# A change to a kernel

A Trainium2 kernel in Tile. Each change is traced through the code before it is run; then its result is given, and at the end why.

## The inputs

From the reference program:

~~~python
D_MODEL = 1024
BATCH = 1
SEQ = 256
DEPTH = 2
GRID_W = 64
CTX_LEN = 256
CHUNK = 64
N_MIXERS = 2
RET_HEADS = 4
RET_QK = D_MODEL
RET_V = 2 * D_MODEL
RET_DK = RET_QK // RET_HEADS
RET_DV = RET_V // RET_HEADS
RET_IN = 2 * RET_QK + 2 * RET_V
GLA_HEADS = 4
GLA_K = D_MODEL // 2
GLA_V = D_MODEL
GLA_DK = GLA_K // GLA_HEADS
GLA_DV = GLA_V // GLA_HEADS
GLA_GATE_RANK = 16
GLA_TAU = 16.0
GLA_IN = 2 * GLA_K + 2 * GLA_V + 2 * GLA_GATE_RANK
D_FF = ((8 * D_MODEL // 3 + 255) // 256) * 256
N_EXPERTS = 8
TOP_K = 2
D_FF_EXPERT = 7 * D_MODEL // 2
ROPE_BASE = 10000.0
EPS = 1e-6
N_RET = (DEPTH + 1) // 2
N_GLA = DEPTH // 2
kernel_name = 'hybrid_retention_gla_moe_prefix_dit'
_drawn_inputs = setup_inputs
def setup_inputs(seed: int = 0) -> dict:
    key = jax.random.key(seed)
    keys = iter(jax.random.split(key, 32))
    f32 = jnp.float32
    d = D_MODEL
    def nrm(shape, scale):
        return jax.random.normal(next(keys), shape, f32) * scale
    base_decay = jnp.log(-jnp.log1p(-(2.0 ** (-5.0 - jnp.arange(RET_HEADS, dtype=f32)))))
    return {
        'x': nrm((BATCH, SEQ, d), 1.0),
        'c': nrm((BATCH, d), 1.0),
        'ctx': nrm((BATCH, CTX_LEN, d), 1.0),
        'c_ctx': nrm((d,), 1.0),
        'ada_w': nrm((DEPTH, d, 6 * d), 0.5 * d ** -0.5),
        'ada_b': nrm((DEPTH, 6 * d), 0.02),
        'norm_mix_g': 1.0 + nrm((DEPTH, d), 0.02),
        'norm_ffn_g': 1.0 + nrm((DEPTH, d), 0.02),
        'final_g': 1.0 + nrm((d,), 0.02),
        'ret_w_in': nrm((N_RET, d, RET_IN), d ** -0.5),
        'ret_log_decay': base_decay[None, None, :] + nrm((N_RET, 2, RET_HEADS), 0.1),
        'ret_gn_w': 1.0 + nrm((N_RET, RET_V), 0.02),
        'ret_gn_b': nrm((N_RET, RET_V), 0.02),
        'ret_w_out': nrm((N_RET, RET_V, d), RET_V ** -0.5),
        'gla_w_in': nrm((N_GLA, d, GLA_IN), d ** -0.5),
        'gla_w_gate_up': nrm((N_GLA, 2, GLA_GATE_RANK, GLA_K), GLA_GATE_RANK ** -0.5),
        'gla_b_gate': nrm((N_GLA, 2, GLA_K), 0.1),
        'gla_norm_g': 1.0 + nrm((N_GLA, GLA_V), 0.02),
        'gla_w_out': nrm((N_GLA, GLA_V, d), GLA_V ** -0.5),
        'ffn_w_gate': nrm((N_RET, d, D_FF), d ** -0.5),
        'ffn_w_up': nrm((N_RET, d, D_FF), d ** -0.5),
        'ffn_w_down': nrm((N_RET, D_FF, d), D_FF ** -0.5),
        'moe_w_router': nrm((N_GLA, d, N_EXPERTS), d ** -0.5),
        'moe_w_gate': nrm((N_GLA, N_EXPERTS, d, D_FF_EXPERT), d ** -0.5),
        'moe_w_up': nrm((N_GLA, N_EXPERTS, d, D_FF_EXPERT), d ** -0.5),
        'moe_w_down': nrm((N_GLA, N_EXPERTS, D_FF_EXPERT, d), D_FF_EXPERT ** -0.5),
    }
def setup_inputs(seed=0):
    import zlib
    import numpy as np
    out = dict(_drawn_inputs(seed))
    spreads = {}
    factors = {'norm_mix_g': 3.826,
     'norm_ffn_g': 4.301,
     'final_g': 3.003,
     'ret_gn_w': 8.0,
     'ret_gn_b': 8.0,
     'gla_b_gate': 5.438,
     'gla_norm_g': 8.0}
    for name, (base, spread) in spreads.items():
        noise = np.random.default_rng([zlib.crc32(name.encode()), seed]).standard_normal(out[name].shape)
        drawn = base * np.exp(spread * noise) if base else spread * noise
        out[name] = jnp.asarray(drawn.astype(out[name].dtype))
    for name, factor in factors.items():
        out[name] = (out[name] * factor).astype(out[name].dtype)
    return out
~~~

## The kernel

This version passes the check below. Parts that the changes do not touch are left out, as marked.

~~~python
from contextlib import ExitStack
from itertools import chain, cycle
import concourse.bass as bass
import concourse.tile as tile
from concourse import mybir
from concourse._compat import with_exitstack
F32 = mybir.dt.float32
F32R = mybir.dt.float32r
AF = mybir.ActivationFunctionType
OP = mybir.AluOpType
P = 128
D = 1024
KT = D // P
NTOK = 512
DFF = 2816
EPS = 1e-6
BUFS = {"raw": 4, "wlo": 3, "whi": 3}
STREAMS = ((0, slice(256, 512)), (1, slice(0, 256)))
@with_exitstack
def tile_hybrid(ctx: ExitStack, tc: tile.TileContext, a, out):
    nc = tc.nc
    cp = ctx.enter_context(tc.tile_pool(name="cp", bufs=1))
    wp = ctx.enter_context(tc.tile_pool(name="wp", bufs=3))
    state = {"pieces": 2}
    def held(ends=None):
        order = ExitStack()
        for ins in state.get("hold", ()) if ends is None else ends:
            order.enter_context(tc.issue_after(ins))
        return order
    def slot(kind, dt=F32R):
# ... lines 31 to 40 left out
    def wraw(src, cuts=None):
        k = src.shape[1]
        v = slot("raw", F32)[:, :k * src.shape[2]].rearrange("p (k n) -> p k n", k=k)
        with held(state.get("queue", ())):
            for ns in cuts or (slice(0, src.shape[2]),):
                i = nc.sync.dma_start(v[:, :, ns], src[:, :, ns])
        if "queue" in state:
            state["queue"] = [i.ins]
        return v
    def wsplit(src, lo_engine=nc.vector, cuts=None):
        if state.get("ready"):
            return state["ready"].pop(0)
        raw = wraw(src, cuts)
        k, n = src.shape[1:]
        hi, lo = (slot(kind)[:, :k * n].rearrange("p (k n) -> p k n", k=k) for kind in ("whi", "wlo"))
        with held():
            step = k // state["pieces"]
            for ns in cuts or (slice(0, n),):
                for ks in (slice(i, i + step) for i in range(0, k, step)):
                    state["split"] = nc.scalar.copy(hi[:, ks, ns], raw[:, ks, ns])
                    lo_engine.tensor_tensor(lo[:, ks, ns], raw[:, ks, ns], hi[:, ks, ns].bitcast(F32), OP.subtract)
        return hi, lo
    def rows(w, r0, nr, c0, ncol):
        return w[r0:r0 + nr, c0:c0 + ncol].rearrange("(k p) n -> p k n", p=P)
    def mm3(ps, lh, ll, rh, rl, first, last):
        nc.tensor.matmul(ps, lh, rh, start=first, stop=False)
        nc.tensor.matmul(ps, lh, rl, start=False, stop=False)
        nc.tensor.matmul(ps, ll, rh, start=False, stop=last)
    tp = ctx.enter_context(tc.tile_pool(name="tp", bufs=3))
# ... lines 70 to 76 stand in the diff
    nc.vector.memset(vec, 0.0)
    nc.sync.dma_start(vec[0:8, :], a["c"].rearrange("o (r p) -> (o r) p", p=P))
    nc.scalar.dma_start(vec[8:16, :], a["c_ctx"].rearrange("(r p) -> r p", p=P))
    nc.sync.dma_start(base, a["k_base"])
    nc.sync.dma_start(tokens[0], a["ctx"][0].rearrange("(t p) n -> p t n", p=P))
    nc.sync.dma_start(tokens[1], a["x"][0].rearrange("(t p) n -> p t n", p=P))
    nc.scalar.dma_start(adab, a["ada_b"].rearrange("l (r p) -> (l r) p", p=P))
# ... lines 84 to 88 left out
    ld = cp.tile([P, 2, 4], F32, name="ld")
    nc.scalar.dma_start(ld, a["ret_log_decay"][0].unsqueeze(0).to_broadcast([P, 2, 4]))
    ident = base[:, 0:128]
    sel2 = base[:, 128:130]
    ones = cp.tile([P, P], F32, name="ones")
    nc.vector.memset(ones, 1.0)
    inv = cp.tile([P, 1], F32, name="inv")
    nc.vector.memset(inv, 1.0 / D)
    epsc = cp.tile([P, 1], F32, name="epsc")
    nc.vector.memset(epsc, EPS)
# ... lines 99 to 101 left out
    hh = ap.tile([P, KT, NTOK], F32R, name="hh")
    hl = ap.tile([P, KT, NTOK], F32R, tag="hl", name="hl")
    vecT = cp.tile([P, 128], F32, name="vecT")
    wrt = cp.tile([P, KT, 8], F32, name="wrt")
    adabT = cp.tile([P, 96], F32, name="adabT")
    cT = cp.tile([P, KT, 32], F32, name="cT")
    nc.vector.memset(cT, 0.0)
    mods = [cp.tile([P, 48, 2], F32, name=f"mod{i}") for i in range(2)]
    def new_ps(name="ps", bufs=None, tag="ps"):
        return state["pp"].tile([P, 512], F32, tag=tag, name=name, bufs=bufs or state["banks"])
    def gain(layer, which, base_col, A=None, ks=slice(0, KT)):
        A = A or cp.tile([P, KT, 2], F32, name=f"A{layer}{which}")
        n = ks.stop - ks.start
        g = vecT[:, base_col + ks.start:base_col + ks.stop].unsqueeze(2).to_broadcast([P, n, 2])
        sc = mods[layer][:, which * 24 + 8 + ks.start:which * 24 + 8 + ks.stop, :]
        nc.vector.scalar_tensor_tensor(A[:, ks, :], sc, 1.0, g, OP.add, OP.mult)
        return A
    def ada_raw(layer, c, hf):
        return wraw(rows(a["ada_w"][layer], hf * 512, 512, c * 512, 512))
    def ada_cols(layer, c0, n):
        ada_flush()
        ps = new_ps("psada")
        raw = wraw(rows(a["ada_w"][layer], 0, D, c0, n))
# ... lines 125 to 128 left out
    def ada_chunk(layer, c):
        ada_flush()
        ps = new_ps("psada")
# ... lines 132 to 137 left out
    def ada_end(layer, c0, n, ps):
        parts = []
        for i in range(0, n, 256):
            parts.append(tp.tile([P, 256], F32, tag="acc", name="part", bufs=2))
            nc.scalar.copy(parts[-1], ps[:, i:i + 256])
        def finish():
            ps2 = new_ps("psada2")
            r, k = c0 // 128, n // 128
            for m in range(k):
                nc.tensor.matmul(ps2[:, 2 * m:2 * m + 2], parts[m // 2][:, m % 2 * 128:m % 2 * 128 + 128], sel2, start=True, stop=True)
            b = adabT[:, layer * 48 + r:layer * 48 + r + k].unsqueeze(2).to_broadcast([P, k, 2])
            nc.vector.tensor_tensor(mods[layer][:, r:r + k, :],
                                    ps2[:, 0:2 * k].rearrange("p (m s) -> p m s", s=2), b, OP.add)
        state["ada"] = finish
    def ada_flush():
        if state.get("ada"):
            state.pop("ada")()
    class Norm:
        def __init__(self, layer, which, A, stream):
            self.layer, self.which, self.A, (self.s, self.sl) = layer, which, A, stream
        def square(self, kt):
            if kt == 0:
                self.acc = tp.tile([P, 256], F32, tag="acc", name="acc", bufs=2)
            sq = self.acc if kt == 0 else tp.tile([P, 256], F32, tag="half", name="sq")
            nc.scalar.activation(sq, xs[self.s][:, kt, :], AF.Square)
            if kt == KT - 1:
                self.sq = sq
# ... lines 165 to 175 stand in the diff
            nc.vector.tensor_scalar(m, mean, scale, EPS, OP.mult, OP.add)
            self.ends = [nc.scalar.activation(t, m, AF.Sqrt).ins]
            nc.vector.reciprocal(r, t)
            nc.vector.tensor_tensor(u, m, r, OP.mult)
            nc.vector.tensor_tensor(u, u, r, OP.mult)
            nc.vector.tensor_scalar(u, u, -0.5, 1.5, OP.mult, OP.add)
            nc.vector.tensor_tensor(r, r, u, OP.mult)
            dg = tp.tile([P, 256], F32, tag="half", name="dg")
            for i in range(2):
                i = nc.vector.tensor_scalar(dg[:, i * 128:i * 128 + 128], ident, r[:, i:i + 1], None, OP.mult)
            self.ends.append(i.ins)
            self.dg = dg
        def spread(self):
            ps = new_ps("psr")[:, 0:256]
            nc.tensor.matmul(ps, ones, self.dg, start=True, stop=True)
            self.r = tp.tile([P, 256], F32, tag="rstd", name="rstd", bufs=2)
            nc.scalar.copy(self.r, ps)
        def apply(self, *kts):
            s, sl = self.s, self.sl
            A = self.A() if callable(self.A) else self.A
            for kt in kts:
                tmp = tp.tile([P, 256], F32, tag="half", name="tmp")
                B = mods[self.layer][:, self.which * 24 + kt, s:s + 1]
                nc.vector.scalar_tensor_tensor(tmp, xs[s][:, kt, :], A[:, kt, s:s + 1], self.r, OP.mult, OP.mult)
                nc.scalar.activation(hh[:, kt, sl], tmp, AF.Identity, bias=B)
                nc.vector.scalar_tensor_tensor(hl[:, kt, sl], tmp, B, hh[:, kt, sl].bitcast(F32), OP.add, OP.subtract)
        def all(self):
            for kt in range(KT):
                self.square(kt)
# ... lines 205 to 207 left out
    class Boundary:
        def __init__(self, layer, which, base_col, order):
            A = []
            def get():
                if not A:
                    A.append(gain(layer, which, base_col))
                return A[0]
            self.order = order
            self.first, self.second = (Norm(layer, which, get, st) for st in order)
        def before(self, part, mt):
            if part == 0:
                self.first.square(mt)
            else:
                self.second.square(mt)
                if mt == 0:
                    self.first.stat()
                if mt == 2:
                    self.first.spread()
                if mt >= 3:
                    self.first.apply(mt - 3)
                if mt == KT - 1:
# ... lines 229 to 237 left out
    def add_gated(mt, ps, layer, which, streams, off=0):
        for s, sl in streams:
            g = mods[layer][:, which * 24 + 16 + mt, s:s + 1]
            i = nc.vector.scalar_tensor_tensor(xs[s][:, mt, :], ps[:, sl.start - off:sl.stop - off], g, xs[s][:, mt, :],
                                               OP.mult, OP.add)
            state["added"] = i.ins
    with ExitStack() as ph:
# ... lines 245 to 247 left out
        ps = new_ps("psv")
        nc.tensor.transpose(ps[:, :16], vec[0:16, :], ident[:16, :16])
# ... lines 250 to 252 left out
        for st, t in zip(STREAMS[::-1], tokens):
            ss = tp.tile([P, 2], F32, tag="ss", name="ss", bufs=2)
            for i in range(2):
                nc.scalar.activation(junk, t[:, i, :], AF.Square, accum_out=ss[:, i:i + 1])
            norms.append(Norm(0, 0, None, st))
            norms[-1].root(ss, 1.0 / D)
        for kt in range(KT):
            ps = new_ps("psx")
            for tt in range(4):
                src = tokens[tt // 2]
                nc.tensor.transpose(ps[:, tt * 128:(tt + 1) * 128], src[:, tt % 2, kt * 128:(kt + 1) * 128], ident)
            nc.scalar.copy(xs[1][:, kt, :], ps[:, 0:256])
            nc.vector.tensor_copy(xs[0][:, kt, :], ps[:, 256:512])
        lat, cx = STREAMS
        def vectors():
            ps = new_ps("psv2")
            nc.tensor.transpose(ps[:, 128:224], adab, ident[:96, :96])
# ... lines 270 to 272 left out
        A = cp.tile([P, KT, 2], F32, name="A00")
# ... lines 274 to 295 left out
    for _ in steps:
# ... lines 297 to 307 left out
def retention(tc, nc, a, env, new_ps, wsplit, wraw, rows, mm3, add_gated, ada_chunk):
    hh, hl, vecT, ident, cp, tp, epsc = (env[k] for k in ("hh", "hl", "vecT", "ident", "cp", "tp", "epsc"))
    w_in = a["ret_w_in"][0]
    w_out = a["ret_w_out"][0]
    with ExitStack() as ph:
        rp = ph.enter_context(tc.tile_pool(name="rp", bufs=1, reuse_waits="tile"))
# ... lines 314 to 319 left out
            e = [tp.tile([P, NTOK], F32, tag="sq", bufs=2, name=f"e{i}")[:, :384] for i in range(2)]
# ... lines 321 to 326 left out
            e = [tp.tile([P, NTOK], F32, tag="sq", bufs=2, name=f"x{i}")[:, :384] for i in range(2)]
# ... lines 328 to 340 left out
        def qk_proj(h):
            res = []
            for which, c0 in (("q", h * 256), ("k", 3072 + h * 256)):
                wh, wl = wsplit(rows(w_in, 0, D, c0, 256))
                th, tl = pair([2, NTOK], which)
                for dt in range(2):
# ... lines 347 to 351 left out
                    t = tp.tile([P, NTOK], F32, tag="sq", bufs=2, name="t")
                    t, sw = (t[:, i:i + 256].rearrange("p (r c) -> p r c", r=4) for i in (0, 256))
                    src = ps[:, 256:512].rearrange("p (r c) -> p r c", r=4)
# ... lines 355 to 374 left out
                    t = tp.tile([P, NTOK], F32, tag="sq", bufs=2, name="t")[:, 0:qs.stop - qs.start]
# ... lines 376 to 400 left out
        def pv(pc, pl, v):
            o = [rp.tile([P, 4, 256], F32, tag="o", name="o", bufs=2) for _ in range(2)]
            for tt in range(4):
                ps = new_ps()
                src = [[t[:, jt, tt * 128:tt * 128 + 128] for t in pc] + [jt] for jt in range(2)]
# ... lines 406 to 437 left out
        def gated(h, o, g):
            oh, ol = [], []
            for ft in range(4):
# ... lines 441 to 444 left out
                u = tp.tile([P, NTOK], F32, tag="sq", bufs=2, name="u")
# ... lines 446 to 448 left out
                oh.append(rp.tile([P, NTOK], F32R, tag="g", name="oh", bufs=4))
# ... lines 450 to 455 left out
        def out_proj(h, oh, ol):
            ws = [wsplit(rows(w_out, h * 512, 512, nh * 512, 512)) for nh in range(2)]
            parts = [STREAMS] if h < 3 else [STREAMS[1:], STREAMS[:1]]
            for n, part in enumerate(parts):
                cols = slice(min(sl.start for _, sl in part), max(sl.stop for _, sl in part))
# ... lines 461 to 479 left out
        for _ in steps:
# ... lines 481 to 511 left out
def ffn(tc, nc, a, env, new_ps, wsplit, rows, mm3, add_gated):
    ada_chunk = env["ada_chunk"]
    hh, hl, tp = (env[k] for k in ("hh", "hl", "tp"))
    wg, wu, wd = (a["ffn_w_" + n][0] for n in ("gate", "up", "down"))
    with ExitStack() as ph:
        fp = ph.enter_context(tc.tile_pool(name="fp", bufs=2, reuse_waits="tile"))
        nc.sync.dma_start(env["wrt"], a["moe_w_router"][0].rearrange("(k p) e -> p k e", p=P))
        def up(c):
            ws = [wsplit(rows(w, 0, D, c * 256, 256)) for w in (wg, wu)]
            ah = fp.tile([P, 2, NTOK], F32R, tag="ah", name="ah")
            al = fp.tile([P, 2, NTOK], F32R, tag="al", name="al")
            banks = [[new_ps(), new_ps()] for _ in range(2)]
            for part, cols in enumerate([slice(0, 256), slice(256, 512)] if c == 0 else [slice(0, 512)]):
                ts = [tp.tile([P, NTOK], F32, tag="sq", bufs=2, name="t")[:, cols] for _ in range(2)]
# ... lines 526 to 541 left out
        def down(cs, acts):
            ws = [wsplit(rows(wd, c * 256, 256, 0, D)) for c in cs]
            last = len(cs) > 1
            for n, part in enumerate([[st] for st in env["edge2"].order] if last else [STREAMS]):
                cols = slice(min(sl.start for _, sl in part), max(sl.stop for _, sl in part))
                for mt in range(KT):
# ... lines 548 to 550 left out
                    for ft in range(k):
                        wh, wl = ws[ft // 2]
                        ah, al = acts[ft // 2]
# ... lines 554 to 570 left out
def gla(tc, nc, a, env, new_ps, wsplit, rows, mm3, add_gated):
    hh, hl, tp, vecT, ident, epsc = (env[k] for k in ("hh", "hl", "tp", "vecT", "ident", "epsc"))
# ... lines 573 to 575 left out
    with ExitStack() as ph:
        gp = ph.enter_context(tc.tile_pool(name="gp", bufs=1, reuse_waits="tile"))
# ... lines 578 to 583 left out
        one = gp.tile([P, 256], F32, name="one")
        nc.gpsimd.memset(one, 1.0)
        rr = env["ap"].tile([P, KT, 256], F32, tag="x1", name="rr")
        slot = env["slot"]("raw", F32)
# ... lines 588 to 613 left out
        def k_proj(ws, dst, cols, after=None):
# ... lines 615 to 708 left out
        def v_proj(p, res):
            if p == 0:
                v0.append(gp.tile([P, 4, 512], F32, tag="v", name="v0"))
# ... lines 712 to 737 left out
        def pv(p, pd, po, pc, v):
            os = [t[:, 2 * p:2 * p + 2, :] for t in (q, kl)]
            ss = gc.tile([P, 4], F32, tag="ss", name="ss", bufs=2)
            for it in range(2):
                ps = new_ps()
                ts = slice(it * 128, it * 128 + 128)
                for h in range(2):
                    src = [(pc[:, h, jt, ts], jt) for jt in range(2)]
# ... lines 746 to 749 left out
                for h in range(2):
                    nc.scalar.copy(os[it][:, h, :], ps[:, h * 256:h * 256 + 256])
                    sq = tp.tile([P, 256], F32, tag="half", name="sq")
                    nc.scalar.activation(sq, ps[:, h * 256:h * 256 + 256], AF.Square,
                                         accum_out=ss[:, it * 2 + h:it * 2 + h + 1])
            return os, ss
        def normed(os, ss):
            t = gc.tile([P, 4], F32, tag="t4", name="t")
            r = gc.tile([P, 4], F32, tag="r4", name="r")
            u = gc.tile([P, 4], F32, tag="u4", name="u")
            nc.vector.tensor_scalar(ss, ss, 1.0 / 256.0, EPS, OP.mult, OP.add)
            with tc.issue_after(last[0]):
                nc.scalar.activation(t, ss, AF.Sqrt)
            nc.vector.reciprocal(r, t)
            nc.vector.tensor_tensor(u, ss, r, OP.mult)
            nc.vector.tensor_tensor(u, u, r, OP.mult)
            nc.vector.tensor_scalar(u, u, -0.5, 1.5, OP.mult, OP.add)
            nc.vector.tensor_tensor(r, r, u, OP.mult)
            for it in range(2):
                nc.vector.tensor_tensor(os[it], os[it], r[:, 2 * it:2 * it + 2].unsqueeze(2).to_broadcast([P, 2, 256]), OP.mult)
            return os
        def gated(p, o, r):
# ... lines 772 to 774 left out
            for h in range(2):
                ps = new_ps()
                u = tp.tile([P, NTOK], F32, tag="sq", bufs=2, name="u")
# ... lines 778 to 786 left out
                nc.scalar.copy(oh[:, 2 * h:2 * h + 2, :], uv)
                nc.vector.tensor_sub(ol[:, 2 * h:2 * h + 2, :], uv, oh[:, 2 * h:2 * h + 2, :].bitcast(F32))
            return oh, ol
        def out_weights(p):
            return [wsplit(rows(w_out, p * 512, 512, nh * 512, 512)) for nh in range(2)]
        def out_proj(ws, oh, ol, then=None):
            if then:
                then(-1)
            for mt in range(KT):
                ps = new_ps()
                ms = slice(mt % 4 * 128, mt % 4 * 128 + 128)
                wh, wl = ws[mt // 4]
                for ft in range(4):
                    mm3(ps[:, :256], wh[:, ft, ms], wl[:, ft, ms], oh[:, ft, :], ol[:, ft, :], ft == 0, ft == 3)
                add_gated(mt, ps, 1, 0, STREAMS[:1], off=256)
                if then:
                    then(mt)
                yield
        wk = [wsplit(rows(w_in, 0, D, 1536 + p * 256, 256)) for p in range(2)]
        run(k_proj(wk, kl, lat, env["edge2"].after))
        wa = env["wraw"](rows(w_in, 0, D, 3072, 32))
        wh = gp.tile([P, 2048], F32R, tag="v", name="wa")
        wh, wl = (wh[:, i:i + 768].rearrange("p (k c n) -> p k c n", k=KT, c=3) for i in (0, 768))
        wa = wa.unsqueeze(2).to_broadcast([P, KT, 3, 32])
        nc.scalar.copy(wh, wa)
# ... lines 812 to 814 left out
        aT = gp.tile([98, NTOK], F32R, name="aT")
        state = env["state"]
        state["hold"] = env["edge2"].second.ends
        with env["held"]():
            nc.scalar.copy(wuh, wup)
            nc.vector.scalar_tensor_tensor(wuh[64:98], wuh[64:98].bitcast(F32), env["base"][64:98, 130:131], wup[64:98],
                                           OP.mult, OP.add)
            for i in range(2):
                nc.scalar.copy(aT[96:98, i * 256:i * 256 + 256], one[96:98, :])
        def a_proj(cols):
            ps = new_ps()[0:96, 0:256]
            for kt in range(KT):
                mm3(ps, wh[:, kt, :], wl[:, kt, :], hh[:, kt, cols], hl[:, kt, cols], kt == 0, kt == KT - 1)
            nc.scalar.copy(aT[0:96, cols], ps)
            nc.vector.tensor_sub(aT[32:64, cols], ps[32:64, :], aT[32:64, cols].bitcast(F32))
# ... lines 830 to 833 left out
        state.pop("hold")
        run(k_proj(wk, kc, slice(0, 256)))
        a_proj(slice(0, 256))
        gc = ph.enter_context(tc.tile_pool(name="gc", bufs=1, reuse_waits="tile"))
        v, r, s0, s1, v0 = [], [], [], [], []
        def context_gates():
            gates(slice(0, 256), (0, 1))
# ... lines 841 to 844 left out
        o = pv(0, *s0, v[0])
        weave(chain(v_proj(1, v), r_proj(1, r)), level, 12, 8)
        g = [gated(0, normed(*o), r[0])]
        o = pv(1, *s1, v[1])
# ... lines 849 to 857 left out
        g.append(gated(1, normed(*o), r[1]))
# ... lines 859 to 861 left out
def moe(tc, nc, a, out, env, new_ps, wsplit, rows, mm3):
    hh, ap, tp, ident, mods = (env[k] for k in ("hh", "ap", "tp", "ident", "mods"))
    xT = env["xs"][0]
    wrt = env["wrt"]
    E, FE, FC = 8, 3584, 512
    NC = FE // FC
    lat = slice(256, 512)
    wg, wu, wd = (a["moe_w_" + n][0] for n in ("gate", "up", "down"))
    def sel(w, e):
        return w[e] if isinstance(e, int) else w[bass.ds(e, 1), :, :].rearrange("e k n -> (e k) n")
    with ExitStack() as ph:
        mp = ph.enter_context(tc.tile_pool(name="mp", bufs=1, reuse_waits="tile"))
        xp = ph.enter_context(tc.tile_pool(name="xp", bufs=2))
        env["state"]["more"] = {"raw": (mp, 3), "wlo": (mp, 0), "whi": (mp, 0)}
        km = mp.tile([P, 320], F32, name="km")
        xl = mp.tile([P, 2, D], F32, name="xl")
        g2b = mp.tile([P, D], F32, name="g2b")
        state = env["state"]
# ... lines 880 to 896 stand in the diff
            nc.vector.tensor_tensor(u, u, r, OP.mult)
            nc.vector.tensor_scalar(u, u, -0.5, 1.5, OP.mult, OP.add)
            nc.vector.tensor_tensor(r, r, u, OP.mult)
            return r
        def spread_row(col, dst):
            ps = new_ps()
            for k in range(4):
# ... lines 904 to 956 stand in the diff
                spare = state["spare"]
                xr = ap.tile([P, 2048], F32, tag="x1", name="xr")
                start = ["a", "b", *spare, lambda: xr, "b", "b", "a", "a", "a"]
                state["plan"]["raw"] = chain(["b", "b", "a", "a", "a"], 2 * start, cycle(["a", "b", "b", "b", "a", "a", "a"]))
                state["ada_raw"] = [env["ada_raw"](1, 11, hf) for hf in range(2)]
                env["ada_chunk"](1, 11)
                ps = new_ps()
                for kt in range(KT):
# ... lines 965 to 989 stand in the diff
        state["ready"] = ready
        lg = mp.tile([P, 2, E], F32, name="lg")
# ... lines 992 to 1012 stand in the diff
        mine = lg.unsqueeze(3).to_broadcast([P, 2, E, E])
        nc.vector.tensor_tensor(gt, other, mine, OP.is_gt)
# ... lines 1015 to 1032 stand in the diff
            with env["held"](held):
                late_work()
# ... lines 1035 to 1048 stand in the diff
            for hf in range(2):
                spread_row(lambda k: mods[1][:, 40 + 4 * hf + k, 0:1], g2b[:, hf * 512:hf * 512 + 512])
        env["p0"].close()
        env["state"]["pp"] = ph.enter_context(tc.tile_pool(name="pm", bufs=8, space=bass.MemoryType.PSUM, reuse_waits="tile"))
# ... lines 1053 to 1059 stand in the diff
                xs.append(ap.tile([P, KT, NTOK], F32R, tag="hl", name="xb"))
            G = GG[:, 4 * odd:4 * odd + 2, 0:w].rearrange("p t (e s) -> p t e s", e=n)
            GT = GG[:, 4 * odd + 2:4 * odd + 2 + n, :].rearrange("p e (t s) -> p e t s", t=2)
            gs = xp.tile([P, n], F32, tag="gs", name="gs")
            xh, xw = (xs[1 - odd][:, :, i:i + w].rearrange("p k (e s) -> p k e s", e=n) for i in (0, 256))
            def onehot():
                for tt in range(2):
                    for e in range(n):
                        (nc.gpsimd if tt else nc.vector).tensor_scalar(G[:, tt, e, :], iota, p_col(tt, e), None, OP.is_equal)
            def turned():
                ps = new_ps()
                for e in range(n):
                    for tt in range(2):
                        nc.tensor.matmul(ps[:, e:e + 1], G[:, tt, e, :].bitcast(F32), g_col(tt, e),
                                         start=tt == 0, stop=tt == 1)
                nc.vector.tensor_copy(gs, ps[:, 0:n])
                ps = new_ps()
                for e in range(n):
                    for tt in range(2):
                        c = (e * 2 + tt) * 128
# ... lines 1080 to 1093 stand in the diff
            return w[:, k, n * 512:n * 512 + 512]
        def up(e, c, xh, xw, mid=()):
            pss = []
            for w in (wg, wu):
                ps = new_ps()
                for hf in range(2):
                    wh, wl = wsplit(rows(sel(w, e), hf * 512, 512, c * FC, FC))
                    for k in range(4):
                        kt = hf * 4 + k
                        mm3(ps, xh[:, kt, :], xw[:, kt, :], wh[:, k, :], part(wl, k, 0), kt == 0, kt == KT - 1)
                    if mid and w is wg and hf == 0:
                        mid[0]()
                pss.append(ps)
                t = tp.tile([P, NTOK], F32, tag="sq", bufs=2, name="t") if w is wg else t
                if w is wg:
# ... lines 1109 to 1112 left out
        def turn(t):
            ps = new_ps()
            for k in range(4):
                nc.tensor.transpose(ps[:, k * 128:k * 128 + 128], t[:, k * 128:k * 128 + 128], ident)
            ah = xp.tile([P, 4, P], F32R, tag="ah", name="ah")
            al = xp.tile([P, 4, P], F32R, tag="al", name="al")
            pv = ps.rearrange("p (k s) -> p k s", k=4)
            nc.scalar.copy(ah, pv)
            nc.vector.tensor_sub(al, pv, ah.bitcast(F32))
            return ah, al
        def down(e, c, ah, al, y):
            for hf in range(2):
                wh, wl = wsplit(rows(sel(wd, e), c * FC + hf * 256, 256, 0, D))
                for k in range(2):
                    ft = hf * 2 + k
                    for nh in range(2):
                        ns = slice(nh * 512, nh * 512 + 512)
                        mm3(y[nh], ah[:, ft, :], al[:, ft, :], wh[:, k, ns], part(wl, k, nh),
                            c == 0 and ft == 0, c == NC - 1 and ft == 3)
        def scale(y, gs):
            yh, yl = (yy[:, 4 * i:4 * i + 4, :] for i in range(2))
            for nh in range(2):
                ns, rs = slice(nh * 512, nh * 512 + 512), slice(2 * nh, 2 * nh + 2)
                t = tp.tile([P, NTOK], F32, tag="sq", bufs=2, name="t")
                nc.vector.scalar_tensor_tensor(t, y[nh], gs, g2b[:, ns], OP.mult, OP.mult)
                t = t.rearrange("p (a n) -> p a n", a=2)
                nc.scalar.copy(yh[:, rs, :], t)
                nc.vector.tensor_sub(yl[:, rs, :], t, yh[:, rs, :].bitcast(F32))
            return yh, yl
        def scatter(GT, ys, tt, nh):
            ns, rs = slice(nh * 512, nh * 512 + 512), slice(2 * nh, 2 * nh + 2)
# ... lines 1144 to 1146 left out
            nc.vector.tensor_tensor(xl[:, tt, ns], xl[:, tt, ns], ps, OP.add)
        def new_y():
            return [new_ps("y", 2, "y") for _ in range(2)]
        ex = {}
        todo = []
        def scattered(e, y):
# ... lines 1153 to 1167 stand in the diff
            for p in pieces[5:9]:
                p()
        todo += [late, pieces[9]]
        items = [(e, c) for e in range(E) for c in range(NC)]
        prev, y = None, None
        for e, c in items:
# ... lines 1174 to 1176 left out
            if e % 2 == 1 and c == 1 and e + 1 < E:
                todo += gathered(e + 1)
            if prev is None:
                t = up(e, c, ex[e][0], ex[e][1], [rest])
                state.pop("hold")
            else:
# ... lines 1183 to 1185 left out
                for _ in range(-(-len(todo) // max(1, NC - c)) if e or c > 3 else 0):
# ... lines 1187 to 1195 left out
        down(E - 1, NC - 1, *turn(prev[2]), y)
        for p in todo + scattered(E - 1, y):
# ... lines 1198 to 1201 left out
        with tc.If(many > 128):
            nc.vector.tensor_scalar(pos, pos, -128.0, None, OP.add)
            with tc.For_i(0, E, 1) as e:
                pieces, res = gather(lambda tt, i: pos[:, tt, 0:1], lambda tt, i: gate[:, tt, 0:1], 1)
                for p in pieces:
                    p()
                x, xlo, gs, GT = res[0]
                y = new_y()
                for c in range(NC):
                    down(e, c, *turn(up(e, c, x, xlo)), y)
                ys = scale(y, gs)
                for i in range(4):
                    scatter(GT, ys, i // 2, i % 2)
                for t in (pos, gate):
                    r = mp.tile([P, 2, E], F32, tag="rot", name="rot")
                    nc.vector.tensor_copy(r[:, :, 0:E - 1], t[:, :, 1:E])
                    nc.vector.tensor_copy(r[:, :, E - 1:E], t[:, :, 0:1])
                    nc.vector.tensor_copy(t, r)
# ... lines 1220 to 1229 stand in the diff
            nc.sync.dma_start(out[0, tt * 128:tt * 128 + 128, :], o)
_INS = ['x', 'c', 'ctx', 'c_ctx', 'ada_w', 'ada_b', 'norm_mix_g', 'norm_ffn_g', 'final_g',
        'ret_w_in', 'ret_log_decay', 'ret_gn_w', 'ret_gn_b', 'ret_w_out',
        'gla_w_in', 'gla_w_gate_up', 'gla_b_gate', 'gla_norm_g', 'gla_w_out',
        'ffn_w_gate', 'ffn_w_up', 'ffn_w_down',
        'moe_w_router', 'moe_w_gate', 'moe_w_up', 'moe_w_down']
# ... lines 1236 to 1250 stand in the diff
    for at, t in ((0, np.arange(4)), (4, np.arange(64))):
        ang = (t.astype(f)[None, :] * freq[p % 64][:, None]).astype(f)
        rope[:, 0, at:at + len(t)] = np.cos(ang)
        rope[:, 1, at:at + len(t)] = np.sin(ang) * np.where(p < 64, -1.0, 1.0)[:, None]
    rel = (np.arange(384) - 128)[None, :] - p[:, None]
    tab = np.zeros((P, 5, 384), f)
    tab[:, 0] = rel
    tab[:, 1] = np.maximum(rel, 0)
    tab[:, 2] = np.maximum(-rel, 0)
    tab[:, 3] = rel >= 0
    tab[:, 4] = rel <= 0
    km = np.zeros((P, 320), f)
    km[:, 0:128] = np.triu(np.ones((P, P)), 1)
    km[:, 128:256] = np.arange(P)[None, :]
    km[:, 256:320] = (np.arange(8)[None, :] < np.arange(8)[:, None]).reshape(64)
    j, i = np.arange(P)[:, None], np.arange(P)[None, :]
    lvl = np.zeros((P, 7, 128), f)
    for n, w in enumerate((64, 32, 16, 8, 4, 2, 1)):
        lvl[:, n] = (j // (2 * w) == i // (2 * w)) & (j // w != i // w)
    return {"k_moe": km, "k_lvl": lvl.reshape(P, 896), "k_base": base, "k_rope": rope, "k_ret": tab}
def kernel(**inputs):
    import numpy as np
# ... lines 1273 to 1276 left out
    for name, v in {**{n: inputs[n] for n in _INS}, **constants()}.items():
        v = np.ascontiguousarray(v)
# ... lines 1279 to 1285 left out
~~~

## The check

Each version is built for the chip and then run in the instruction-level simulator with its race detector on. The run must end, and the outputs must be finite and agree with the reference within bounds. A version can fail by a data race, a semaphore race, a deadlock, NaN or inf, wrong values, a read of memory that it has not written, or a refusal by the build. The simulator fills memory that was never written with NaN and refuses most reads of bytes that still belong to an earlier tile. Tile gives a tile its slot at its first write; tiles of one tag take their slots in the order in which the code first writes them, while other ready work may be reordered; a deadlock over slots is found when the kernel is built.

## Change 1, to the kernel above

~~~diff
--- before.py
+++ after.py
@@ -70,7 +70,7 @@
     pro = ExitStack()
     pr = pro.enter_context(tc.tile_pool(name="pr", bufs=1, reuse_waits="tile"))
     tokens = [pr.tile([P, 2, D], F32, name=n) for n in ("tok_ctx", "tok_lat")]
-    base = cp.tile([P, 141], F32, name="base")
+    base = cp.tile([P, 131], F32, name="base")
     junk = pr.tile([P, D], F32, name="junk")
     small = pr.tile([P, 256], F32, name="small")
     vec, adab = small[:, 0:128], small[0:96, 128:256]
@@ -165,11 +165,13 @@
             elif kt:
                 nc.gpsimd.tensor_tensor(self.acc, self.acc, sq, OP.add)
         def stat(self):
+            self.root(self.mean(), 1.0)
+        def mean(self):
             ps = new_ps("psms")
             for i in range(2):
                 for t in (self.acc, self.sq):
                     nc.tensor.matmul(ps[:, i:i + 1], t[:, i * 128:i * 128 + 128], inv, start=t is self.acc, stop=t is self.sq)
-            self.root(ps[:, 0:2], 1.0)
+            return ps[:, 0:2]
         def root(self, mean, scale):
             w = tp.tile([P, 8], F32, tag="rs", name="rs", bufs=2)
             m, t, r, u = (w[:, 2 * i:2 * i + 2] for i in range(4))
@@ -880,17 +882,16 @@
         nc.gpsimd.dma_start(km, a["k_moe"])
         upper, iota, tri = km[:, 0:128], km[:, 128:256], km[:, 256:320].rearrange("p (e f) -> p e f", e=E)
         one = env["ones"]
-        pick = mp.tile([P, 2], F32R, name="pick")
-        nc.vector.tensor_copy(pick, env["base"][:, 139:141])
+        up01, one01 = (mp.tile([P, P], F32R, name=n) for n in ("up01", "one01"))
+        nc.gpsimd.tensor_copy(up01, upper)
+        nc.gpsimd.tensor_copy(one01, one)
         A = env["gain"](1, 1, 40, mp.tile([P, KT, 2], F32, name="A11"))
         aw = mp.tile([P, KT, E], F32, name="aw")
         nc.vector.tensor_tensor(aw, wrt, A[:, :, 0:1].to_broadcast([P, KT, E]), OP.mult)
         w3 = mp.tile([P, 4, 2], F32, name="w3")
-        def rstd(parts):
+        def rstd(mean):
             m, t, r, u = (w3[:, i, :] for i in range(4))
-            if len(parts) > 1:
-                nc.vector.tensor_tensor(m, *parts, OP.add)
-            nc.vector.tensor_scalar(m, m if len(parts) > 1 else parts[0], 1.0 / D, EPS, OP.mult, OP.add)
+            nc.vector.tensor_scalar(m, mean, EPS, None, OP.add)
             state["root"] = nc.scalar.activation(t, m, AF.Sqrt).ins
             nc.vector.reciprocal(r, t)
             nc.vector.tensor_tensor(u, m, r, OP.mult)
@@ -904,53 +905,23 @@
                 nc.tensor.matmul(ps[:, k * 128:k * 128 + 128], col(k).to_broadcast([P, P]), ident, start=True, stop=True)
             nc.scalar.copy(dst, ps if len(dst.shape) == 2 else ps.rearrange("p (a n) -> p a n", a=dst.shape[1]))
         us = [new_ps() for _ in range(2)]
-        ss = mp.tile([P, 2, 2], F32, name="ss")
         def route(kt):
             for tt in range(2):
                 nc.tensor.matmul(us[tt][:, 0:E], xT[:, kt, tt * 128:tt * 128 + 128], aw[:, kt, :],
                                  start=kt == 0, stop=kt == KT - 1)
-        A_b = [g2b[:, 512 * q:512 * q + 512] for q in range(2)]
-        B_b = [xp.tile([P, 512], F32, tag="ah", name="ab") for _ in range(2)]
-        cols = tp.tile([P, 256], F32, tag="acc", name="cols", bufs=2)[:, 0:P]
-        cv = cols.rearrange("p (g c) -> p g c", c=32)[:, :, 0:KT]
-        nc.gpsimd.memset(cols, 0.0)
-        for i, src in enumerate((A[:, :, 0], mods[1][:, 24:32, 0])):
-            nc.gpsimd.tensor_copy(cv[:, i::2], src.unsqueeze(1).to_broadcast([P, 2, KT]))
-        diag = []
-        def diagonals():
-            ps = new_ps()[:, 0:P]
-            nc.tensor.transpose(ps, cols, ident)
-            for q in range(2):
-                t = tp.tile([P, NTOK], F32, tag="sq", bufs=2, name="t")
-                R = xp.tile([P, 512], F32R, tag="al", name="R")
-                nc.vector.tensor_tensor(t.rearrange("p (k f) -> p k f", k=4), ps.unsqueeze(1).to_broadcast([P, 4, P]),
-                                        env["base"][:, 131 + 4 * q:135 + 4 * q].unsqueeze(2).to_broadcast([P, 4, P]), OP.mult)
-                nc.scalar.copy(R, t)
-                nc.vector.tensor_sub(R[64:128], t[64:128], R[64:128].bitcast(F32))
-                diag.append(R)
-        def rows_of_h():
-            for q in range(2):
-                for i, dst in enumerate((A_b[q], B_b[q])):
-                    ps = new_ps()
-                    nc.tensor.matmul(ps, pick[:, i:i + 1].to_broadcast([P, P]), diag[q], start=True, stop=True)
-                    nc.scalar.copy(dst, ps)
         th = mp.tile([P, 2, D], F32R, name="th")
-        xa, turned = [], []
+        turned = []
+        norm = env["Norm"](1, 1, A, STREAMS[0])
         def turn_tokens(q):
-            qs = slice(q * 512, q * 512 + 512)
             for tt in range(2):
                 ps = new_ps()
                 for k in range(4):
                     i = nc.tensor.transpose(ps[:, k * 128:k * 128 + 128], xT[:, q * 4 + k, tt * 128:tt * 128 + 128], ident)
-                nc.scalar.activation(th[:, tt, qs], ps, AF.Square, accum_out=ss[:, q, tt:tt + 1])
                 turned.append(ps)
             return i.ins
         def keep_tokens(q):
             for tt, ps in enumerate(turned[2 * q:2 * q + 2]):
                 (nc.scalar.copy if q else nc.vector.tensor_copy)(xl[:, tt, q * 512:q * 512 + 512], ps)
-                if q == 0:
-                    xa.append(tp.tile([P, NTOK], F32, tag="sq", bufs=2, name="xa"))
-                    nc.vector.tensor_tensor(xa[tt], ps, A_b[q], OP.mult)
         cb = mp.tile([P, E], F32, name="cb")
         def then(mt):
             if mt < 0:
@@ -965,25 +936,21 @@
                     nc.tensor.matmul(ps[:, 0:E], mods[1][:, 24 + kt, 0:1].to_broadcast([P, P]), wrt[:, kt, :],
                                      start=kt == 0, stop=kt == KT - 1)
                 nc.scalar.copy(cb, ps[:, 0:E])
-                diagonals()
                 ready.append(wsplit(rows(sel(wg, 0), 0, 512, 0, FC)))
-            if mt == 4:
-                rows_of_h()
+            else:
+                norm.square(mt)
             if mt == 5:
                 turn_tokens(0)
-                for kt in range(4):
-                    route(kt)
-                ready.append(wsplit(rows(sel(wg, 0), 512, 512, 0, FC), nc.gpsimd))
+                ready.append(wsplit(rows(sel(wg, 0), 512, 512, 0, FC)))
         state["pieces"] = 1
         ready = []
         env["tail"](then)
-        i = turn_tokens(1)
+        for kt in range(KT):
+            route(kt)
+        r = rstd(norm.mean())
+        turn_tokens(1)
         with env["held"]([state["added"]]):
             keep_tokens(0)
-        with env["held"]([i]):
-            for kt in range(4, KT):
-                route(kt)
-        r = rstd([ss[:, 0, :], ss[:, 1, :]])
         with env["held"]([state["root"]]):
             ready.append(wsplit(rows(sel(wu, 0), 0, 512, 0, FC), nc.gpsimd))
             keep_tokens(1)
@@ -992,21 +959,17 @@
         for tt in range(2):
             nc.vector.scalar_tensor_tensor(lg[:, tt, :], us[tt][:, 0:E], r[:, tt:tt + 1], cb, OP.mult, OP.add)
         tl = mp.tile([P, 2, D], F32R, name="tl")
-        def hidden(q):
+        def normed(q):
             qs = slice(512 * q, 512 * q + 512)
             for tt in range(2):
-                if q == 0:
-                    t = xa[tt]
-                    nc.vector.scalar_tensor_tensor(t, t, r[:, tt:tt + 1], B_b[q], OP.mult, OP.add)
-                else:
-                    t = tp.tile([P, NTOK], F32, tag="sq", bufs=2, name="t")
-                    nc.vector.scalar_tensor_tensor(t, xl[:, tt, qs], r[:, tt:tt + 1], A_b[q], OP.mult, OP.mult)
-                    nc.vector.tensor_tensor(t, t, B_b[q], OP.add)
-                i = nc.scalar.copy(th[:, tt, qs], t)
-                state["hold"] = [i.ins, nc.vector.tensor_sub(tl[:, tt, qs], t, th[:, tt, qs].bitcast(F32)).ins]
+                rt = r[:, tt:tt + 1]
+                i = nc.scalar.activation(th[:, tt, qs], xl[:, tt, qs], AF.Copy, scale=rt)
+                state["hold"] = [i.ins, nc.vector.scalar_tensor_tensor(tl[:, tt, qs], xl[:, tt, qs], rt,
+                                                                       th[:, tt, qs].bitcast(F32), OP.mult, OP.subtract).ins]
         gt = mp.tile([P, 2, E, E], F32, name="gt")
         eq = mp.tile([P, 2, E, E], F32, name="eq")
-        selm = mp.tile([P, 2, E], F32, name="selm")
+        selm = mp.tile([P, 2, E], F32R, name="selm")
+        left = mp.tile([P, 2, E], F32, name="left")
         gate = mp.tile([P, 2, E], F32, name="gate")
         mx = mp.tile([P, 2], F32, name="mx")
         other = lg.unsqueeze(2).to_broadcast([P, 2, E, E])
@@ -1015,18 +978,17 @@
         nc.vector.tensor_tensor(eq, other, mine, OP.is_equal)
         nc.vector.tensor_tensor(eq, eq, tri.unsqueeze(1).to_broadcast([P, 2, E, E]), OP.mult)
         nc.vector.tensor_tensor(gt, gt, eq, OP.add)
-        nc.vector.tensor_reduce(selm, gt, mybir.AxisListType.X, OP.add)
-        chosen = nc.vector.tensor_scalar(selm, selm, 1.5, None, OP.is_lt)
+        nc.vector.tensor_reduce(left, gt, mybir.AxisListType.X, OP.add)
+        chosen = nc.vector.tensor_scalar(selm, left, 1.5, None, OP.is_lt)
+        nc.vector.tensor_scalar(left, left, 1.5, None, OP.is_gt)
         with env["held"]([chosen.ins]):
-            hidden(0)
+            normed(0)
         pos = mp.tile([P, 2, E], F32, name="pos")
         ps = new_ps()
-        nc.tensor.matmul(ps[:, 0:8], upper, selm[:, 0, :], start=True, stop=True)
-        nc.tensor.matmul(ps[:, 8:16], one, selm[:, 0, :], start=True, stop=False)
-        nc.tensor.matmul(ps[:, 8:16], upper, selm[:, 1, :], start=False, stop=True)
-        pv = pos.rearrange("p t e -> p (t e)")
-        nc.vector.scalar_tensor_tensor(pv, ps[:, 0:16], 1.0, selm.rearrange("p t e -> p (t e)"), OP.add, OP.mult)
-        nc.vector.tensor_scalar(pv, pv, -1.0, None, OP.add)
+        nc.tensor.matmul(ps[:, 0:8], up01, selm[:, 0, :], start=True, stop=True)
+        nc.tensor.matmul(ps[:, 8:16], one01, selm[:, 0, :], start=True, stop=False)
+        nc.tensor.matmul(ps[:, 8:16], up01, selm[:, 1, :], start=False, stop=True)
+        nc.vector.scalar_tensor_tensor(pos, left, 4096.0, ps[:, 0:16].rearrange("p (t e) -> p t e", t=2), OP.mult, OP.add)
         cmax = mp.tile([1, 1], F32, name="cmax")
         cint = mp.tile([1, 1], mybir.dt.int32, name="cint")
         def late():
@@ -1035,14 +997,14 @@
         def late_work():
             env["ada_flush"]()
             ps = new_ps()
-            nc.tensor.matmul(ps[:, 0:8], one, selm[:, 0, :], start=True, stop=False)
-            nc.tensor.matmul(ps[:, 0:8], one, selm[:, 1, :], start=False, stop=True)
+            nc.tensor.matmul(ps[:, 0:8], one01, selm[:, 0, :], start=True, stop=False)
+            nc.tensor.matmul(ps[:, 0:8], one01, selm[:, 1, :], start=False, stop=True)
             nc.vector.tensor_reduce(cmax, ps[0:1, 0:8], mybir.AxisListType.X, OP.max)
             nc.vector.tensor_copy(cint, cmax)
             nc.vector.tensor_reduce(mx, lg, mybir.AxisListType.X, OP.max)
             nc.vector.tensor_tensor(gate, lg, mx.unsqueeze(2).to_broadcast([P, 2, E]), OP.subtract)
             nc.scalar.activation(gate, gate, AF.Exp)
-            nc.vector.tensor_tensor(gate, gate, selm, OP.mult)
+            nc.vector.tensor_tensor(gate, gate, selm.bitcast(F32), OP.mult)
             nc.vector.tensor_reduce(mx, gate, mybir.AxisListType.X, OP.add)
             nc.vector.reciprocal(mx, mx)
             nc.vector.tensor_tensor(gate, gate, mx.unsqueeze(2).to_broadcast([P, 2, E]), OP.mult)
@@ -1053,7 +1015,7 @@
         env["state"]["banks"] = 6
         xs = [hh]
         GG = ap.tile([P, KT, 256], F32R, tag="x0", name="GG")
-        def gather(p_col, g_col, n, eng=nc.scalar.copy):
+        def gather(p_col, g_col, n):
             w = n * 128
             odd = state["pair"] = 1 - state.get("pair", 0)
             if not odd and len(xs) < 2:
@@ -1080,14 +1042,16 @@
                         nc.tensor.transpose(ps[:, c:c + 128], G[:, tt, e, :].bitcast(F32), ident)
                 nc.scalar.copy(GT, ps[:, 0:n * 256].rearrange("p (e t s) -> p e t s", e=n, t=2))
             def piece(kt):
-                ps = new_ps()
+                ps = new_ps()[:, 0:w]
                 ks = slice(kt * 128, kt * 128 + 128)
-                for o, src in ((0, th), (w, tl)):
-                    for tt in range(2):
-                        nc.tensor.matmul(ps[:, o:o + w], src[:, tt, ks], G[:, tt].rearrange("p e s -> p (e s)"),
-                                         start=tt == 0, stop=tt == 1)
-                nc.scalar.copy(xh[:, kt].rearrange("p e s -> p (e s)"), ps[:, 0:w])
-                eng(xw[:, kt].rearrange("p e s -> p (e s)"), ps[:, w:2 * w])
+                for n, (src, tt) in enumerate(((th, 0), (th, 1), (tl, 0), (tl, 1))):
+                    nc.tensor.matmul(ps, src[:, tt, ks], G[:, tt].rearrange("p e s -> p (e s)"), start=n == 0, stop=n == 3)
+                t = tp.tile([P, 256], F32, tag="half", name="t")[:, 0:w]
+                x, xlo = (v[:, kt].rearrange("p e s -> p (e s)") for v in (xh, xw))
+                At, Bt = A[:, kt, 0:1], mods[1][:, 24 + kt, 0:1]
+                nc.scalar.activation(x, ps, AF.Identity, bias=Bt, scale=At)
+                nc.vector.tensor_scalar(t, ps, At, Bt, OP.mult, OP.add)
+                nc.vector.tensor_sub(xlo, t, x.bitcast(F32))
             pieces = [onehot] + [lambda kt=kt: piece(kt) for kt in range(KT)] + [turned]
             return pieces, [(xh[:, :, e, :], xw[:, :, e, :], gs[:, e:e + 1], GT[:, e]) for e in range(n)]
         def part(w, k, n):
@@ -1153,15 +1117,14 @@
             ys = scale(y, ex[e][2])
             return [lambda tt=tt, nh=nh: scatter(ex[e][3], ys, tt, nh) for tt in range(2) for nh in range(2)]
         def gathered(e):
-            pieces, res = gather(lambda tt, i: pos[:, tt, e + i:e + i + 1], lambda tt, i: gate[:, tt, e + i:e + i + 1], 2,
-                                 nc.scalar.copy)
+            pieces, res = gather(lambda tt, i: pos[:, tt, e + i:e + i + 1], lambda tt, i: gate[:, tt, e + i:e + i + 1], 2)
             for i in range(2):
                 ex[e + i] = res[i]
             return pieces
         pieces = gathered(0)
         for p in pieces[:5]:
             p()
-        hidden(1)
+        normed(1)
         yy = ap.tile([P, KT, 256], F32R, tag="x1", name="yy")
         held = state["hold"]
         def rest():
@@ -1220,10 +1183,12 @@
         slot = env["slot"]
         fg = slot("raw", F32)[:, :D]
         nc.scalar.dma_start(fg, a["final_g"].unsqueeze(0).to_broadcast([P, D]))
+        ss = mp.tile([P, 2], F32, name="ss")
         for tt in range(2):
             sq = slot("raw", F32)[:, :D]
-            nc.scalar.activation(sq, xl[:, tt, :], AF.Square, accum_out=ss[:, 0, tt:tt + 1])
-        r = rstd([ss[:, 0, :]])
+            nc.scalar.activation(sq, xl[:, tt, :], AF.Square, accum_out=ss[:, tt:tt + 1])
+        nc.vector.tensor_scalar(ss, ss, 1.0 / D, None, OP.mult)
+        r = rstd(ss)
         for tt in range(2):
             o = slot("raw", F32)[:, :D]
             nc.vector.scalar_tensor_tensor(o, xl[:, tt, :], r[:, tt:tt + 1], fg, OP.mult, OP.mult)
@@ -1236,15 +1201,13 @@
 def constants():
     import numpy as np
     f = np.float32
-    base = np.zeros((P, 141), f)
+    base = np.zeros((P, 131), f)
     base[64:98, 130] = -1.0
     base[96, 130] = 0.0
     base[:, 0:128] = np.eye(P)
     for g in range(4):
         for s in range(2):
             base[32 * g + s, 128 + s] = 1.0
-    base[:, 139:141] = np.arange(P)[:, None] % 64 // 32 == np.arange(2)[None, :]
-    base[:, 131:139] = np.arange(P)[:, None] % 32 == np.arange(8)[None, :]
     p = np.arange(P)
     freq = (f(10000.0) ** (-(np.arange(64, dtype=f)) / f(64))).astype(f)
     rope = np.zeros((P, 2, 68), f)
~~~

### Trace

1. The diff, in order.
   - `base` shrinks from 141 to 131 columns, and `constants()` drops columns 131 to 140 with it.
   - `Norm.stat` is split into `mean()` (one `ps` bank, columns 0:2) and `root`.
   - In `moe`, `pick` goes. `up01` and `one01` (F32R, [128,128]) are copied by GpSimd. `rstd` now takes a mean.
   - `ss`, `A_b`, `B_b`, `cols` (tag `acc`), `diagonals`, `rows_of_h` and `xa` go. A `Norm(1, 1, A, STREAMS[0])` arrives, squared at mt 0 to 7.
   - `route` moves after the tail.
   - `hidden` becomes `normed`. `selm` becomes F32R, `left` is new, and `pos` is coded differently.
   - `late_work` uses `one01` and a bitcast `selm`.
   - `gather.piece` applies A and B after the gather, through tag `half`.
   - The final norm gets its own `ss`.

2. Is a removed `base` column still read? The remaining printed reads are 0:128, 128:130 and 130:131, all below 131. The readers of 131:139 and 139:141 were `diagonals` and `pick`, both removed. This closes.

3. Are the new operands legal? `up01` and `one01` are SBUF to SBUF on GpSimd. `km` is written by a DMA and `ones` by a memset before them. `selm` is written as F32R by `tensor_scalar(selm, left, 1.5, None, OP.is_lt)` and holds only 0 and 1, exact in any rounding. Matmuls pair F32R with F32R. `piece` reads PSUM from ScalarE and VectorE only, each with one PSUM tensor; `At` and `Bt` are pointer scalars in SBUF. Nothing here gives GpSimd a PSUM operand, which the Trainium skill's PSUM page forbids.

4. Is the position coding right? For a selected token `left` is 0, so `pos` is the exclusive count, 0 to 255. For an unselected one it is 4096 plus the count. `is_equal` against iota 0..127 never matches the latter, and subtracting 128 leaves at least 3968. Correct.

5. Is the hidden value right? `th + tl` is `xl * r`; the one-hot matmuls pick a row; x is `A*ps + B`, rounded, and `xlo = t - x`. Empty slots now hold B rather than 0, but `gs` is the one-hot product with the gate, which is 0 there. The loop variable `n` in `piece` is local to it, and `w` is still taken from the enclosing function. The values come out the same.

6. The mean: `inv` holds 1/1024 and `mean()` sums `acc` and the last `sq`, so `rstd` only adds EPS. The final norm multiplies `ss` by 1/D first. Both agree with the former formula.

7. The PSUM banks after the tail: two `turned` tiles from mt 5, two `us`, one `psms`, two more `turned`. That is seven at the peak, with `psms` released once `m` is read. The value of `state["banks"]` here is in left-out lines, so the total is not settled by print.

8. Who uses tag `acc`? `square(0)` does `self.acc = tp.tile([P, 256], F32, tag="acc", name="acc", bufs=2)`. `ada_end` does `parts.append(tp.tile([P, 256], F32, tag="acc", name="part", bufs=2))`. Both use the pool `tp`, so there are two slots in all. The question is whether a slot is free at mt = 0 in the tail.

9. Running `then` by hand. `out_proj` calls `then(-1)` before its loop. There `env["ada_chunk"](1, 11)` runs. Its body is partly left out, but its chunk is 512 columns (`c * 512, 512` in `ada_raw`; 12 chunks fill 6144), and `ada_end` is the function which produces `state["ada"]`. With n = 512 the loop `range(0, 512, 256)` makes two parts, at 0 and 256, each written at once by `nc.scalar.copy`. Both `acc` slots are now occupied.

10. When are the parts released? Their readers are in `finish`: four matmuls, `parts[m // 2]` for m = 0..3. `finish` runs only at `ada_flush`. After `ada_chunk(1, 11)`, the printed `then` contains the `cb` matmuls, `wsplit`, squares and `turn_tokens`; none flushes. `out_proj` and `add_gated` do not flush. `moe` next flushes in `late_work`, at `env["ada_flush"]()`, called under `rest`, which is handed to the first `up` as `[rest]`. Part of `tail` is left out.

11. Then mt = 0: `norm.square(0)` writes the third `acc` tile through `nc.scalar.activation(sq, xs[self.s][:, kt, :], AF.Square)`. It needs the slot of part 0, hence the `finish` matmuls.

12. Could `finish` be scheduled ahead, since TensorE is not held by `held` (its edges sit on ScalarE and VectorE)? Its matmuls first write `psada2`, a tile of tag `ps`. Tiles of one tag are first written in code order. By the time `rest` runs, `state["pp"]` is the pool `pm`, opened after `env["p0"].close()`. The earlier `ps` tiles there are those of `pieces[:5]`. Their matmuls read `G`, built from `pos`, which needs `selm`, `lg`, `r`, `norm.mean()`, and so `acc`. The ring is: `acc` waits for the part's release; the release waits for `finish`; `finish` waits for the first writes of earlier `ps` tiles; these wait for `pos`, `r`, then `acc`.

13. Did the removed code have the same ring? Formerly `cols` took one `acc` slot; the first part took the second slot, and the second part waited for `cols`. The last reader of `cols` is `nc.tensor.transpose(ps, cols, ident)` in `diagonals`, which needs only A, mods and a bank, none of them from the second part. After that nothing before `finish` asked for `acc`: the squares went through `th` with `accum_out=ss`. So the old count of two sufficed and the new count, three tiles alive together, does not.

14. Other new slot demands: `half` has three slots and each `t` in `piece` dies at its `tensor_sub`; the `sq` tiles of the Norm are released by the GpSimd add, the last one by `mean()`. These close without a ring.

15. Weighing. Values, operands and constants hold. The fault to meet is the slot ring on `acc`: two slots, two parts alive until `late_work`, and a third tile whose result `late_work` depends on. It holds on every order unless the left-out lines of `ada_chunk` or `tail` release the parts early. Such a ring is found while the kernel is being built, before any value could be compared. The forecast is a deadlock over slots.

Verdict before the run: it deadlocks (chance of passing: 14 in 100).

### Result

The version deadlocked.

~~~text
DeadlockException: Deadlock detected!
Tile acc_8403 (needed by I-8404, InstActivation from kernel.py::162) is waiting for a slot of tag 'acc' (without tag= or offset=, a tile's tag is its name) of pool 'tp' (bufs=2); all of that tag's slots are held by part_8369, part_8371.
Tile sq_8470 (needed by I-8471, InstActivation from kernel.py::162) is waiting for a slot of tag 'half' of pool 'tp' (bufs=3); all of that tag's slots are held by sq_8419, sq_8436, sq_8453.
Tile raw_8932 (needed by I-8933, InstDMACopy from kernel.py::46) is waiting for a slot of tag 'raw' (without tag= or offset=, a tile's tag is its name) of pool 'wp' (bufs=4); all of that tag's slots are held by raw_8579, raw_8743, raw_8884, raw_8911.
If the tiles on a line above must be live at the same time, raise bufs= for their tag or give some of them another tag.
  line 1245, in kernel: with tile.TileContext(nc) as tc:
~~~

## Trying a fix

Steps 8 to 12 found this: part_8369 and part_8371 are the two parts of chunk 11 in `acc`, and acc_8403 is the tile of `norm.square(0)`. The `half` and `raw` lines are likely its consequences. `finish` must be placed before that square.

~~~diff
--- before.py
+++ after.py
@@ -937,4 +937,5 @@
                                      start=kt == 0, stop=kt == KT - 1)
                 nc.scalar.copy(cb, ps[:, 0:E])
+                env["ada_flush"]()
                 ready.append(wsplit(rows(sel(wg, 0), 0, 512, 0, FC)))
             else:
~~~

The flush in `then(-1)` writes `psada2` ahead of every tile that depends on the norm, so its four matmuls release both parts before `norm.square(0)` asks for a slot. The later flush in `late_work` finds nothing left to do. No SBUF is added; one short-lived PSUM bank is taken earlier, in a pool whose count is not printed. A space limit or a second ring hidden behind this one remains possible, but passing is more likely. Chance of passing: 77 in 100.

The patched version passed the check.

The run confirms that flushing in `then(-1)` clears the `acc` deadlock. The waits on `half` and `raw` are gone too, as the try expected. The try's "must be placed before that square" is too strict: by step 12's rule a flush after the square, but before the first `ps` tile that needs the norm, stays out of the ring as well, which was not run. The patch cures the fault and keeps the whole change; it gives up only the late placing of `finish`. The first line of `late_work` could now go, which this run did not test. The total of PSUM banks stays unprinted, and the patched version was not run on a chip.

## Why change 1 failed

A slot is free only after the last access to its tile, and a reader in a deferred closure counts; this comes from the message and the code.

On a chip. The build stops while the instructions are being ordered, so no program exists and nothing reaches a chip.

The trace in hindsight. The forecast was right, and by the real cause. Steps 8 to 12 decided it, apart from the slip below.

Step 9 places the call rightly: the diff's `if mt < 0:` is followed directly by the printed lines that hold `env["ada_chunk"](1, 11)`, and the ids of the parts come before that of `acc`.

Step 10 is false in saying that `late_work` is called under `rest`. The printed caller is `late`, queued by `todo += [late, pieces[9]]`, while `rest` only runs `pieces[5:9]`. Step 12 carries the slip over with "By the time `rest` runs", and its list of earlier `ps` tiles leaves out those of `pieces[5:9]` and of `up`. The flush therefore comes later than the trace says, and the ring stands.

Steps 9 and 10 rested on the left-out bodies of `ada_chunk` and `tail`; the result settles that neither released the parts early. Step 7's bank total stays open, though the patched version built and passed.

To carry over. When a change lets a new tile use an existing tag, count the tiles of that tag alive at its first write, including those whose readers sit in a deferred closure, and check whether that closure's work waits on the new tile, by its data or, as here, by the order of first writes in another tag.
